# A change to a kernel

A Trainium2 kernel in raw Bass. Each change is traced through the code before it is run; then its result is given, and at the end why.

## The inputs

From the reference program:

~~~python
D_MODEL = 1024
BATCH = 1
SEQ = 2048
DEPTH = 1
HEAD_DIM = 64
MIX_WIDTH = D_MODEL
RWKV_WIDTH = MIX_WIDTH // 2
ATTN_WIDTH = MIX_WIDTH - RWKV_WIDTH
RWKV_HEADS = RWKV_WIDTH // HEAD_DIM
ATTN_Q_HEADS = ATTN_WIDTH // HEAD_DIM
ATTN_KV_HEADS = 2
ATTN_GROUP = ATTN_Q_HEADS // ATTN_KV_HEADS
DECAY_LORA = 64
ICLR_LORA = 64
GATE_LORA = 128
N_DIRS = 2
WINDOW = 128
BLOCK = 128
REL_BUCKETS = 32
REL_MAX_DIST = 128
D_FF = ((8 * D_MODEL // 3 + 127) // 128) * 128
CONV_WIDTH = 3
NORM_EPS = 1e-6
LNX_EPS = 64e-5
RWKV_SPLITS = [RWKV_WIDTH, 2 * RWKV_WIDTH, 3 * RWKV_WIDTH,
               3 * RWKV_WIDTH + DECAY_LORA, 3 * RWKV_WIDTH + DECAY_LORA + ICLR_LORA]
RWKV_COLS = 3 * RWKV_WIDTH + DECAY_LORA + ICLR_LORA + GATE_LORA
KV_COLS = ATTN_KV_HEADS * HEAD_DIM
ATTN_COLS = ATTN_WIDTH + 2 * KV_COLS
N_IN = RWKV_COLS + ATTN_COLS
kernel_name = "hybrid_rwkv7_swa_convglu_encoder"
_drawn_inputs = setup_inputs
def setup_inputs(seed: int = 0) -> dict:
    key = jax.random.key(seed)
    ks = jax.random.split(key, 26)
    L, C = DEPTH, RWKV_WIDTH
    nrm = lambda k, shape, s: jax.random.normal(k, shape, jnp.float32) * s
    return {
        "x": nrm(ks[0], (BATCH, SEQ, D_MODEL), 1.0),
        "g_mix": 1.0 + nrm(ks[1], (L, D_MODEL), 0.02),
        "w_in": nrm(ks[2], (L, D_MODEL, N_IN), D_MODEL ** -0.5),
        "mu_prev": jax.random.uniform(ks[3], (L, RWKV_COLS), jnp.float32, 0.0, 0.5),
        "mu_next": jax.random.uniform(ks[4], (L, RWKV_COLS), jnp.float32, 0.0, 0.5),
        "w0": jax.random.uniform(ks[5], (L, N_DIRS, C), jnp.float32, -6.5, -1.0),
        "w2": nrm(ks[6], (L, N_DIRS, DECAY_LORA, C), 0.1),
        "a0": nrm(ks[7], (L, N_DIRS, C), 0.3),
        "a2": nrm(ks[8], (L, N_DIRS, ICLR_LORA, C), 0.5 * ICLR_LORA ** -0.5),
        "g2": nrm(ks[9], (L, GATE_LORA, C), GATE_LORA ** -0.5),
        "k_k": 0.85 + nrm(ks[10], (L, C), 0.05),
        "k_a": 1.0 + nrm(ks[11], (L, C), 0.05),
        "r_k": nrm(ks[12], (L, RWKV_HEADS, HEAD_DIM), 0.1),
        "lnx_w": 1.0 + nrm(ks[13], (L, C), 0.02),
        "lnx_b": nrm(ks[14], (L, C), 0.01),
        "q_gain": 1.0 + nrm(ks[15], (L, HEAD_DIM), 0.02),
        "k_gain": 1.0 + nrm(ks[16], (L, HEAD_DIM), 0.02),
        "rel_bias": nrm(ks[17], (REL_BUCKETS, ATTN_Q_HEADS), 0.3),
        "sink": nrm(ks[18], (L, ATTN_Q_HEADS), 0.5),
        "w_out": nrm(ks[19], (L, MIX_WIDTH, D_MODEL), MIX_WIDTH ** -0.5),
        "g_ffn": 1.0 + nrm(ks[20], (L, D_MODEL), 0.02),
        "w_up": nrm(ks[21], (L, D_MODEL, 2 * D_FF), D_MODEL ** -0.5),
        "conv_w": nrm(ks[22], (L, CONV_WIDTH, 2 * D_FF), CONV_WIDTH ** -0.5),
        "conv_b": nrm(ks[23], (L, 2 * D_FF), 0.01),
        "w_down": nrm(ks[24], (L, D_FF, D_MODEL), D_FF ** -0.5),
    }
def setup_inputs(seed=0):
    import zlib
    import numpy as np
    out = dict(_drawn_inputs(seed))
    spreads = {}
    factors = {'g_mix': 3.504,
     'w2': 4.276,
     'lnx_w': 28.062,
     'lnx_b': 60.821,
     'q_gain': 8.0,
     'k_gain': 8.0,
     'rel_bias': 7.87,
     'sink': 8.0,
     'g_ffn': 12.647,
     'conv_b': 24.917}
    for name, (base, spread) in spreads.items():
        noise = np.random.default_rng([zlib.crc32(name.encode()), seed]).standard_normal(out[name].shape)
        drawn = base * np.exp(spread * noise) if base else spread * noise
        out[name] = __import__('jax').numpy.asarray(drawn.astype(out[name].dtype))
    for name, factor in factors.items():
        out[name] = (out[name] * factor).astype(out[name].dtype)
    return out
~~~

## The kernel

This version passes the check below. Parts that the changes do not touch are left out, as marked.

~~~python
from contextlib import ExitStack
import numpy as np
import concourse.bass as bass
from concourse import mybir
ALU = mybir.AluOpType
ACT = mybir.ActivationFunctionType
AX_X = mybir.AxisListType.X
F32 = mybir.dt.float32
F32R = mybir.dt.float32r
P = 128
T = 2048
DM = 1024
KD = DM // P
NT = 512
TN = T // NT
HD = 64
RW = 512
RU = RW // P
# ... lines 19 to 61 left out
def prime(eng, sems):
    for s in sems:
        eng.sem_inc(s, 1)
# ... lines 65 to 127 left out
def start_block(nc, K):
    with ExitStack() as ctx:
# ... lines 130 to 144 left out
        def loaded(eng, n):
            if n == 0:
                eng.wait_ge(S["const_in"], 32)
            eng.wait_ge(S[f"x_in{n}"], 16 * KD if n == 0 else 16)
# ... lines 149 to 188 left out
def attn_project_block(nc, K):
    with ExitStack() as ctx:
# ... lines 191 to 206 left out
        with nc.Block() as block:
# ... lines 208 to 214 left out
            def _(pe):
                def sums(g):
# ... lines 217 to 228 left out
                for m in range(QK + 1):
                    for n in range(TN):
# ... lines 231 to 243 left out
                        if 1 <= g <= VG:
                            sums(g - 1)
# ... lines 246 to 248 left out
            STEPS = TN - 1 + KD
            product_done = lambda g: g // TN * STEPS + (g % TN + 1 if g % TN < TN - 1 else STEPS)
            @block.scalar
            def _(act):
# ... lines 253 to 256 left out
                def split(m):
                    act.wait_ge(S["w_in"], 16 * m + 16)
                    for k in range(KD):
                        if m >= 1:
                            act.wait_ge(S["projected"], (m - 1) * STEPS + TN - 1 + k + 1)
# ... lines 262 to 305 left out
def end_phase(nc, sems):
    nc.clear_and_free_semaphores(list(sems.values()))
    nc.all_engine_barrier()
def attention_block(nc, K):
    HH = AH // 2
    with ExitStack() as ctx:
# ... lines 312 to 334 left out
        def wait(eng, name, value):
            if not isinstance(value, int) or value > 0:
                eng.wait_ge(S[name], value)
        def item(b, h):
            return (b, h) if h >= 0 else (b - 1, h + AH)
        def blocks(eng, body):
            body(0)
            body(1)
            with eng.Fori(2, NB - 1) as b:
                body(b)
            body(NB - 1)
        with nc.Block() as block:
# ... lines 347 to 360 left out
            def _(pe):
# ... lines 362 to 396 left out
                def slot(b, h, scores=True):
                    if scores:
                        score(b, h)
                    for lag, stage in ((2, turn), (3, weigh)):
                        if has(item(b, h - lag)[0]) and (scores or h - lag < 0):
                            stage(*item(b, h - lag))
# ... lines 403 to 408 left out
            def _(act):
                act.wait_ge(S["q_zeroed"], 1)
                def stage(b, j):
                    rows = slice(HD * j, HD * j + HD)
                    wait(act, "scored", b * AH - AH + HH * j + HH)
                    nc.scalar.activation(q_heads[rows, HH * j:HH * j + HH, :],
                                         K.qk[rows, 0:HH, bass.ds(b * P, P)], ACT.Copy,
                                         scale=HD ** -0.5).then_inc(S[f"q_staged{j}"], 1)
# ... lines 417 to 431 left out
                def body(b):
                    lo, hi = window(b)
                    for h in range(AH):
# ... lines 435 to 442 left out
                        if h == 1:
                            if has(b - 1):
                                sink_exp(b - 1, 1)
                                stage(b, 1)
                        if h == 5:
                            sink_exp(b, 0)
                            if not (isinstance(b, int) and b == NB - 1):
                                stage(b + 1, 0)
                        if h == 6 and has(b - 1):
                            copy_out(b - 1)
                stage(0, 0)
                stage(0, 1)
# ... lines 455 to 512 left out
def rwkv_project_block(nc, K):
    RKV = 3 * RU
    with ExitStack() as ctx:
# ... lines 516 to 530 left out
        with nc.Block() as block:
# ... lines 532 to 549 left out
            def pairs(eng, tile):
                for b in range(2):
                    tile(0, b, True, False)
                with eng.Fori(1, R_TILES // 2 - 1) as i:
# ... lines 554 to 634 left out
def gates_block(nc, K):
    CN = NT // L
    with ExitStack() as ctx:
# ... lines 638 to 652 left out
        done = lambda eng, name, n: eng.wait_ge(S[name], n + 2)
        free = lambda eng, name, n: eng.wait_ge(S[name], n + 1)
        def over(eng, body):
            with eng.Fori(0, TN // 2) as i:
# ... lines 657 to 750 left out
def recurrence_block(nc, K):
# ... lines 752 to 755 left out
    with ExitStack() as ctx:
# ... lines 757 to 819 left out
        def done(eng, name, d, c, j=0, per=1):
            eng.wait_ge(S[name][d], c * per + j + 2)
        def free(eng, name, d, c, j=0, per=1):
            eng.wait_ge(S[name][d], c * per + j + 1)
        def start_transpose(eng, tt, d, c):
            done(eng, "asb", d, c)
            eng.wait_ge(S["dm"][d], c * ND + 1)
            tt(DT[d][:, :, :], a_low[d][:, :, :], over_units(mask_of("pair_low2")), ALU.mult).then_inc(
                S["dt0"][d], 1)
            done(eng, "dt0", d, c)
            tt(DT[d][:, :, :], DT[d][:, :, :], over_units(K.const("ident")), ALU.add).then_inc(
                S["dt1"][d], 1)
        def chunks(eng, prep0, main):
            prep0(0)
            with eng.Fori(0, LAST) as c:
# ... lines 835 to 1111 left out
                        done(dve, "ab", d, c)
                        free(dve, "u", d, c)
                        tt(halves2(D[d]), twice(B1[:, :, 0:L]), blocks2(mask_of("pair_up2")),
                           ALU.mult).then_inc(S["d0"][d], 1)
                        done(dve, "d0", d, c)
                        tt(D[d][:, :, :], D[d][:, :, :], ident, ALU.add).then_inc(S["d1"][d], 1)
                        free(dve, "y", d, c)
                        tt(halves2(rb_bd[d]), twice(B1[:, :, L:]), blocks2(mask_of("incl2")),
                           ALU.mult).then_inc(S["rb"][d], 1)
                        done(dve, "ak", d, c)
                        tt(halves2(rk_bd[d]), twice(B2[:, :, L:]), blocks2(mask_of("incl2")),
                           ALU.mult).then_inc(S["rk"][d], 1)
                        free(dve, "x", d, c)
                        tt(halves2(ak_bd[d]), twice(B2[:, :, 0:L]), blocks2(mask_of("strict2")),
                           ALU.mult).then_inc(S["akb"][d], 1)
                        if d == 1:
                            start_transpose(dve, tt, d, c)
                    for d in range(2):
                        done(dve, "bt", d, c)
                        free(dve, "h", d, c)
                        nc.vector.tensor_copy(btok_bd[d][:, :, :], bank[d][1][:, :, :]).then_inc(
                            S["bb"][d], 1)
                    for l in range(ND):
                        for d in range(2):
                            done(dve, "dm", d, c, l, ND)
                            tt(D[d][:, :, :], bank[d][1][:, :, :], D[d][:, :, :], ALU.add).then_inc(
                                S["dup"][d], 1)
                        if l < NT_:
                            for d in range(2):
                                done(dve, "dtm", d, c, l, NT_)
                                tt(DT[d][:, :, :], bank[d][2][:, :, :], DT[d][:, :, :], ALU.add).then_inc(
                                    S["dtup"][d], 1)
                        if nxt:
                            for d in range(2):
                                if l == 0:
                                    prep_scan(c + 1, d)
                                if l == ND - 1:
                                    prep_scaled(c + 1, d)
                    for d in range(2):
                        done(dve, "u", d, c)
                        free(dve, "y", d, c)
                        tt(us[d][:, :, :], bank[d][0][:, :, :], xs[d][:, :, :], ALU.add).then_inc(S["uc"][d], 1)
                    for d in range(2):
                        done(dve, "y", d, c)
                        to = K.y[:, :, tokens(c, d)]
                        done(dve, "h", d, c)
                        tt(H[d][:, :, :], bank[d][1][:, :, :], H[d][:, :, :], ALU.add).then_inc(
                            S["h1"][d], 1)
                        for rows, cols in HALVES:
                            op = tt(to[rows], turn(bank[d][2][rows, :, cols], d), to[rows], ALU.add)
                        op.then_inc(S["y_add"][d], 1)
                        done(dve, "h1", d, c)
                        done(dve, "dec_live", d, c)
                        tt(H[d][:, :, :], H[d][:, :, :],
                           dec_live[d][:, :].unsqueeze(2).to_broadcast([P, RU, P]), ALU.mult).then_inc(
                            S["h2"][d], 1)
                def prep0(c):
                    for f in (prep_scan, prep_scaled):
                        for d in range(2):
                            f(c, d)
                chunks(dve, prep0, main)
        end_phase(nc, {(n, d): s[d] for n, s in S.items() for d in range(2)} | {"i": init})
def finish_rwkv_block(nc, K):
    STEPS = TN * RU
    with ExitStack() as ctx:
        sb = lambda n, s: ctx.enter_context(nc.sbuf_tensor("finish_" + n, s, F32))
        ps = lambda n, s: ctx.enter_context(nc.psum_tensor("finish_" + n, s, F32))
        S = semaphores(nc, ctx, "finish", [
            "mean", "square_mean", "dot", "gate", "centred", "norm0", "key3", "bonus", "with_bonus", "done",
            "squared", "log", "inv", "norm1", "key1", "key0", "key2", "attn_in", "w_in", "rkv_in0",
            "rkv_in1", "rest"])
        rkv = sb("rkv", [P, 2, NT // L, 3 * RU, L])
        icl = sb("icl", [P, 2, 2, NT // L, RU, L])
        g2 = sb("g2", [P, RW])
        yc, sq, inv, z, key, bonus = (sb(n, [P, 2, NT]) for n in ("yc", "sq", "inv", "z", "key", "bonus"))
        rest = sb("rest", [P, RU])
        p_mean, p_var, p_dot, p_gate = (ps(n, [P, 2, NT]) for n in ("p_mean", "p_var", "p_dot", "p_gate"))
        by_chunk = lambda ap: ap.rearrange("p (c t) -> p c t", t=L)
        def done(eng, name, g):
            if g >= 0:
# ... lines 1192 to 1197 stand in the diff
                        n, u = step // RU, step % RU
                        stage(step, step % 2, n, n % 2, u)
        toks = lambda n: slice(n * NT, (n + 1) * NT)
        loaded = lambda eng, n: eng.wait_ge(S[f"rkv_in{n % 2}"], 48 * (n // 2 + 1))
        with nc.Block() as block:
            @block.sync
            def _(sp):
                for n in range(TN):
                    at = slice(n * (NT // L), (n + 1) * (NT // L))
                    for name in ("bonus", "key3", "key2", "key0"):
                        done(sp, name, (n - 1) * RU - 1)
                    sp.dma_start(rkv[:, n % 2].rearrange("p c m t -> p c (m t)"),
                                 K.rkv.rearrange("c p m t -> p c (m t)")[:, at, :]).then_inc(
                        S[f"rkv_in{n % 2}"], 16)
                    for d in range(2):
                        g = GATES.index(f"iclr{d}") * RU * L
                        sp.dma_start(icl[:, n % 2, d].rearrange("p c m t -> p c (m t)"),
                                     K.gates.rearrange("c p m t -> p c (m t)")[:, at, g:g + RU * L]).then_inc(
                            S[f"rkv_in{n % 2}"], 16)
                    if n == 0:
                        sp.dma_start(g2[:, :], K.d["g2"]).then_inc(S["w_in"], 16)
                sp.dma_start(K.attn[:, :, :], K.attn_out).then_inc(S["attn_in"], 16)
                sp.wait_ge(S["attn_in"], 16)
            @block.tensor
            def _(pe):
                ones = K.const("heads_ones")
                def mean(g, b, n, nb, u):
                    done(pe, "centred", g - 2)
                    pe.matmul(p_mean[:, b], ones, K.y[:, u, toks(n)], start=True, stop=True).then_inc(
                        S["mean"], 1)
                def sums(g, b, n, nb, u):
                    done(pe, "squared", g)
                    done(pe, "log", g - 2)
                    pe.matmul(p_var[:, b], ones, sq[:, b], start=True, stop=True).then_inc(
                        S["square_mean"], 1)
                    done(pe, "key3", g)
                    done(pe, "bonus", g - 2)
                    pe.matmul(p_dot[:, b], ones, key[:, b], start=True, stop=True).then_inc(S["dot"], 1)
                    if g == 0:
                        pe.wait_ge(S["w_in"], 16)
# ... lines 1238 to 1244 stand in the diff
                act.wait_ge(S["rest"], 1)
                def key_and_square(g, b, n, nb, u):
                    done(act, "key0", g)
                    nc.scalar.activation(key[:, b], key[:, b], ACT.Identity, scale=K.vec("k_a", u),
                                         bias=rest[:, u:u + 1]).then_inc(S["key1"], 1)
                    done(act, "centred", g)
                    done(act, "square_mean", g - 2)
                    nc.scalar.activation(sq[:, b], yc[:, b], ACT.Square).then_inc(S["squared"], 1)
                def inverse_root(g, b, n, nb, u):
                    done(act, "square_mean", g)
                    done(act, "norm0", g - 2)
                    nc.scalar.activation(inv[:, b], p_var[:, b], ACT.Ln, scale=1.0 / HD,
                                         bias=K.vec("ln_eps")).then_inc(S["log"], 1)
                    done(act, "log", g)
                    nc.scalar.activation(inv[:, b], inv[:, b], ACT.Exp, scale=-0.5).then_inc(S["inv"], 1)
                def affine(g, b, n, nb, u):
# ... lines 1261 to 1267 stand in the diff
                def iclr_sum(g, b, n, nb, u):
                    loaded(pool, n)
                    done(pool, "dot", g - 2)
                    tt(by_chunk(key[:, b]), icl[:, nb, 0, :, u, :], icl[:, nb, 1, :, u, :],
                       ALU.add).then_inc(S["key0"], 1)
                def times_k(g, b, n, nb, u):
# ... lines 1274 to 1293 stand in the diff
                    done(dve, "inv", g)
# ... lines 1295 to 1311 stand in the diff
    with ExitStack() as ctx:
        sb = lambda n, s, t=F32: ctx.enter_context(nc.sbuf_tensor("out_" + n, s, t))
        S = semaphores(nc, ctx, "out", ["w_in0", "w_in1", "x_in", "w_hi", "w_lo", "mix_hi", "mix_lo",
                                        "summed", "added", "saved"])
        w = sb("w", [P, 2, 2, KD, P])
        w_hi = sb("w_hi", [P, 2, 2, P], F32R)
        w_lo = sb("w_lo", [P, 2, 2, P], F32R)
        mix_hi = sb("mix_hi", [P, 2, T], F32R)
        mix_lo = sb("mix_lo", [P, 2, T], F32R)
        xt = sb("xt", [P, 2, T])
        p_o = ctx.enter_context(nc.psum_tensor("out_p", [P, 2, TN, NT], F32))
        mix = lambda k: K.y[:, k] if k < RU else K.attn[:, k - RU]
        steps = [(mp, k) for mp in range(MP) for k in range(KD)]
        with nc.Block() as block:
            @block.sync
            def _(sp):
                def save(mp):
                    for i in range(2):
                        sp.wait_ge(S["added"], (2 * mp + i + 1) * TN)
                        sp.dma_start(K.x2_dram[2 * mp + i], K.x2[:, 2 * mp + i]).then_inc(S["saved"], 16)
                for mp in range(MP):
                    if mp >= 2:
                        sp.wait_ge(S["w_lo"], (mp - 1) * KD)
                    for i in range(2):
                        sp.dma_start(w[:, mp % 2, i], K.d["w_out"][2 * mp + i]).then_inc(
                            S[f"w_in{mp % 2}"], 16)
                    if mp >= 1:
                        save(mp - 1)
                    sp.dma_start(xt[:, :, :], K.d["xT"][:, 2 * mp:2 * mp + 2, :]).then_inc(S["x_in"], 16)
                save(MP - 1)
                sp.wait_ge(S["saved"], 16 * KD)
            @block.tensor
            def _(pe):
                for g, (mp, k) in enumerate(steps):
                    b = g % 2
                    pe.wait_ge(S["w_lo"], g + 1)
                    pe.wait_ge(S["mix_lo"], g + 1)
                    for i in range(2):
                        for n in range(TN):
                            if k == 0 and mp >= 1:
                                pe.wait_ge(S["added"], ((mp - 1) * 2 + i) * TN + n + 1)
                            toks = slice(n * NT, (n + 1) * NT)
                            product(pe, p_o[:, i, n], w_hi[:, b, i], w_lo[:, b, i], mix_hi[:, b, toks],
                                    mix_lo[:, b, toks], k == 0, k == KD - 1).then_inc(S["summed"], 1)
            SUMS = 2 * TN
            @block.scalar
            def _(act):
                for g, (mp, k) in enumerate(steps):
                    b = g % 2
                    if g >= 2:
                        act.wait_ge(S["summed"], (g - 1) * SUMS)
                    act.wait_ge(S[f"w_in{mp % 2}"], 32 * (mp // 2 + 1))
                    nc.scalar.copy(w_hi[:, b], w[:, mp % 2, :, k]).then_inc(S["w_hi"], 1)
                    nc.scalar.copy(mix_hi[:, b], mix(k)).then_inc(S["mix_hi"], 1)
            @block.vector
            def _(dve):
                def split(g):
                    mp, k = steps[g]
                    b = g % 2
                    dve.wait_ge(S["w_hi"], g + 1)
                    nc.vector.tensor_tensor(w_lo[:, b], w[:, mp % 2, :, k], w_hi[:, b].bitcast(F32),
                                            ALU.subtract).then_inc(S["w_lo"], 1)
                    dve.wait_ge(S["mix_hi"], g + 1)
                    nc.vector.tensor_tensor(mix_lo[:, b], mix(k), mix_hi[:, b].bitcast(F32),
                                            ALU.subtract).then_inc(S["mix_lo"], 1)
                split(0)
                for g, (mp, k) in enumerate(steps):
                    if g + 1 < len(steps):
                        split(g + 1)
                    if k == KD - 1:
                        dve.wait_ge(S["x_in"], 16 * (mp + 1))
                        for i in range(2):
                            for n in range(TN):
                                dve.wait_ge(S["summed"], g * SUMS + i * TN + n + 1)
                                toks = slice(n * NT, (n + 1) * NT)
                                nc.vector.tensor_tensor(K.x2[:, 2 * mp + i, toks], p_o[:, i, n], xt[:, i, toks],
                                                        ALU.add).then_inc(S["added"], 1)
        end_phase(nc, S)
def second_norm_block(nc, K):
    with ExitStack() as ctx:
# ... lines 1392 to 1396 left out
        programs = norm_programs(K, S, lambda k, n: K.x2[:, k, n * NT:(n + 1) * NT], lambda eng, n: None,
# ... lines 1398 to 1409 left out
def up_block(nc, K):
    with ExitStack() as ctx:
# ... lines 1412 to 1426 left out
        def pairs(eng, body):
            with eng.Fori(0, FT - 1) as j:
                body(j, False)
            body(FT - 1, True)
        with nc.Block() as block:
# ... lines 1432 to 1451 left out
            def _(pe):
                prime(pe, [S[n] for n in by_pe])
                def body(j, last):
                    for half, c in enumerate("gv"):
# ... lines 1456 to 1465 left out
            def _(act):
# ... lines 1467 to 1474 left out
                def body(j, last):
                    for half, c in enumerate("gv"):
# ... lines 1477 to 1492 left out
            def _(dve):
# ... lines 1494 to 1502 left out
                def body(j, last):
                    for half, c in enumerate("gv"):
# ... lines 1505 to 1525 left out
def down_block(nc, K):
    SLOTS = FT // 2
    with ExitStack() as ctx:
# ... lines 1529 to 1543 left out
        def quarters(eng, body):
            with eng.Fori(0, TN - 1) as n:
# ... lines 1546 to 1738 left out
~~~

## The check

Each version is built for the chip and then run in the instruction-level simulator with its race detector on. The run must end, and the outputs must be finite and agree with the reference within bounds. A version can fail by a data race, a semaphore race, a deadlock, NaN or inf, wrong values, a read of memory that it has not written, or a refusal by the build. The simulator fills memory that was never written with NaN and refuses most reads of bytes that still belong to an earlier tile. The race detector takes semaphore waits and drains, with what follows from them, as order. Queue order serves between TensorE's matmuls and transposes, except in the row-tile case below; on another engine it does not order a compute instruction's write after an earlier compute instruction's read, whatever the distance. It also counts as data races, when nothing orders them, two engines on one PSUM bank and 32-partition quadrant, reads included; two matmuls from different row tiles of one tiling mode into one bank and quadrant; and two Pool instructions in which different Q7 cores both read or both write the same 16 partitions, the cores being counted from each operand's start partition. A wait on an engine's compute instruction covers its earlier compute instructions. Most reads of SBUF or PSUM bytes last written under another tensor's name are refused, padding included.

## Change 1, to the kernel above

~~~diff
--- before.py
+++ after.py
@@ -1192,6 +1192,13 @@
                 eng.wait_ge(S[name], g + 1)
         def steps(eng, *stages):
             for g in range(STEPS + len(stages) - 1):
+                for lag, stage in reversed(list(enumerate(stages))):
+                    if 0 <= g - lag < STEPS:
+                        step = g - lag
+                        n, u = step // RU, step % RU
+                        stage(step, step % 2, n, n % 2, u)
+        def stepsA(eng, *stages):
+            for g in range(STEPS + len(stages) - 1):
                 for lag, stage in enumerate(stages):
                     if 0 <= g - lag < STEPS:
                         step = g - lag
@@ -1238,7 +1245,7 @@
                     done(pe, "done", g - 2)
                     pe.matmul(p_gate[:, b], g2[:, u * P:(u + 1) * P], K.xg[:, toks(n)], start=True,
                               stop=True).then_inc(S["gate"], 1)
-                steps(pe, mean, sums)
+                stepsA(pe, mean, sums)
             @block.scalar
             def _(act):
                 act.preload_act_table_set("natural_log_exp_and_others")
@@ -1261,7 +1268,7 @@
                     done(act, "norm0", g)
                     nc.scalar.activation(z[:, b], z[:, b], ACT.Identity, scale=K.vec("lnx_w", u),
                                          bias=K.vec("lnx_b", u)).then_inc(S["norm1"], 1)
-                steps(act, key_and_square, inverse_root, affine)
+                stepsA(act, key_and_square, inverse_root, affine)
             @block.gpsimd
             def _(pool):
                 tt = nc.gpsimd.tensor_tensor
@@ -1274,20 +1281,20 @@
                     done(pool, "key1", g)
                     tt(by_chunk(key[:, b]), by_chunk(key[:, b]), rkv[:, nb, :, RU + u, :],
                        ALU.mult).then_inc(S["key2"], 1)
-                steps(pool, iclr_sum, times_k)
+                stepsA(pool, iclr_sum, times_k)
             @block.vector
             def _(dve):
                 nc.vector.tensor_scalar(rest[:, :], K.vec("k_a"), -2.0, 2.0, ALU.mult, ALU.add).then_inc(
                     S["rest"], 1)
                 tt = nc.vector.tensor_tensor
                 stt = nc.vector.scalar_tensor_tensor
-                def centre_and_key(g, b, n, nb, u):
+                def centre(g, b, n, nb, u):
                     done(dve, "mean", g)
                     done(dve, "squared", g - 2)
                     done(dve, "norm0", g - 2)
                     stt(out=yc[:, b], in0=p_mean[:, b], scalar=-1.0 / HD, in1=K.y[:, u, toks(n)],
                         op0=ALU.mult, op1=ALU.add).then_inc(S["centred"], 1)
-                def bonus_and_norm(g, b, n, nb, u):
+                def key_and_norm(g, b, n, nb, u):
                     done(dve, "key2", g)
                     stt(out=by_chunk(key[:, b]), in0=by_chunk(key[:, b]), scalar=K.vec("r_k", u),
                         in1=rkv[:, nb, :, u, :], op0=ALU.mult, op1=ALU.mult).then_inc(S["key3"], 1)
@@ -1295,17 +1302,17 @@
                     done(dve, "with_bonus", g - 2)
                     done(dve, "done", g - 2)
                     tt(z[:, b], yc[:, b], inv[:, b], ALU.mult).then_inc(S["norm0"], 1)
+                def bonus_and_gate(g, b, n, nb, u):
                     done(dve, "dot", g)
                     tt(by_chunk(bonus[:, b]), by_chunk(p_dot[:, b]), rkv[:, nb, :, 2 * RU + u, :],
                        ALU.mult).then_inc(S["bonus"], 1)
-                def gated(g, b, n, nb, u):
                     done(dve, "bonus", g)
                     done(dve, "norm1", g)
                     tt(z[:, b], z[:, b], bonus[:, b], ALU.add).then_inc(S["with_bonus"], 1)
                     done(dve, "with_bonus", g)
                     done(dve, "gate", g)
                     tt(K.y[:, u, toks(n)], z[:, b], p_gate[:, b], ALU.mult).then_inc(S["done"], 1)
-                steps(dve, centre_and_key, bonus_and_norm, gated)
+                steps(dve, centre, key_and_norm, bonus_and_gate)
         end_phase(nc, S)
 def out_project_block(nc, K):
     MP = KD // 2
~~~

### Trace

1. The hunks in order.
 - Hunk 1: `steps` now walks its stages with `reversed(list(enumerate(stages)))`. The old body, with plain `enumerate(stages)`, is kept as `stepsA`. Indices `step`, `step % 2`, `n`, `n % 2`, `u` keep their formulas.
 - Hunk 2: TensorE calls `stepsA(pe, mean, sums)`; it touches p_mean, p_var, p_dot and p_gate.
 - Hunk 3: ScalarE calls `stepsA(act, key_and_square, inverse_root, affine)`; key, sq, inv, z.
 - Hunk 4: Pool calls `stepsA(pool, iclr_sum, times_k)`; key, icl, rkv.
 - Hunk 5: on VectorE `centre_and_key` is renamed `centre`, and `bonus_and_norm` becomes `key_and_norm`. Their bodies at the start are unchanged.
 - Hunk 6: the `dot` wait and the bonus product move from the lag 1 stage to the lag 2 stage, now `bonus_and_gate`. VectorE calls `steps(dve, centre, key_and_norm, bonus_and_gate)`, the reversed walk. Semaphores touched: dot, bonus, norm1, with_bonus, gate, done.

2. Hunk 1, helper semantics. `STEPS = TN * RU` = 4 * 4 = 16. With three stages the loop makes 18 trips. Under `stepsA`, trip g issues lag 0 for step g, then lag 1 for g-1, then lag 2 for g-2. Under `steps`, trip g issues lag 2 for g-2, lag 1 for g-1, then lag 0 for g. The guard `0 <= g - lag < STEPS` is the same, so every stage runs 16 times in ascending order. The wait is `if g >= 0: eng.wait_ge(S[name], g + 1)`, so item g needs g+1 increments. Each stage does one `then_inc(..., 1)` per name and item, so the counts are consistent.

3. Hunks 2 to 4. `stepsA` is textually the old `steps`, so the programs of TensorE, ScalarE and Pool keep their instruction order. Only VectorE changes its order. The question for every semaphore is then whether the other engines still get what they need from VectorE in time.

4. First trips of the four programs by hand.
 - VectorE trip 0: lags 2 and 1 are out of range; `centre(0)` waits mean >= 1 and gives centred = 1.
 - VectorE trip 1: `key_and_norm(0)`, then `centre(1)`.
 - VectorE trip 2: `bonus_and_gate(0)`, `key_and_norm(1)`, `centre(2)`.
 - ScalarE trip 0: `key_and_square(0)`. Trip 1: `key_and_square(1)`, then `inverse_root(0)`.
 - Pool trip 0: `iclr_sum(0)`. Trip 1: `iclr_sum(1)`, `times_k(0)`.
 - TensorE trip 0: `mean(0)`. Trip 1: `mean(1)`, `sums(0)`.

5. Progress of step item 0. TensorE `mean(0)` has no wait from `done(pe, "centred", -2)` and gives mean = 1. VectorE `centre(0)` runs: centred = 1. Pool `iclr_sum(0)` gives key0 = 1 after the loads. ScalarE `key_and_square(0)` passes key0 >= 1 and gives key1 = 1, passes `done(act, "centred", 0)` with centred = 1 and gives squared = 1. Pool `iclr_sum(1)` has no dot wait (g-2 = -1) and gives key0 = 2; `times_k(0)` passes key1 >= 1 and gives key2 = 1. TensorE `mean(1)` needs only centred of item -1, so mean = 2.

6. VectorE trip 1, `key_and_norm(0)`. `done(dve, "key2", 0)` passes with key2 = 1, and the product gives key3 = 1. The next line is `done(dve, "inv", g)`, that is inv >= 1. Who raises inv? Only ScalarE's `inverse_root`, by the Exp with `.then_inc(S["inv"], 1)`. TensorE meanwhile finishes `sums(0)`: squared >= 1 and key3 >= 1 hold, so square_mean = 1 and dot = 1. `inverse_root(0)` therefore has its input ready; the remaining question is whether ScalarE reaches it.

7. ScalarE trip 1. `key_and_square(1)` comes before `inverse_root(0)` because `stepsA` takes lag 0 first. It passes key0 >= 2 and gives key1 = 2. Then it meets `done(act, "centred", g)` with g = 1, that is centred >= 2. The second increment of centred comes from `centre(1)`. In VectorE's program `centre(1)` stands after `key_and_norm(0)` in trip 1, and VectorE is waiting there for inv >= 1. So:
 - VectorE waits inv >= 1 before `centre(1)`;
 - ScalarE waits centred >= 2 before `inverse_root(0)`.
Each wait is satisfied only by an instruction behind the other. Could an engine pass its own wait? The Trainium skill's PSUM page says the ScalarE and VectorE queues are strict FIFO, so neither skips ahead.

8. Could another increment open either wait? The names "centred" and "inv" are raised at one place each in the printed block, and no `prime` on them is printed. `done` uses g+1 here, unlike the primed blocks' n+2. The body of `semaphores` is left out, but a passing scheme in which done means g+1 starts from zero. TensorE and Pool only read centred, key1 and similar names. The cycle stands. In the old order `centre(1)` preceded the lag 1 stage of item 0, which is what released ScalarE.

9. Hunk 6 for ordering. `bonus_and_gate(g)` waits dot(g) before the bonus product and bonus(g) before the sum. TensorE's `done(pe, "bonus", g - 2)` guards p_dot[:, b], and in `sums(g)` item g-2's bonus is at VectorE trip g, ahead of `key_and_norm(g-1)` there. The reuse of z[:, b] in `key_and_norm(g)` waits with_bonus(g-2) and done(g-2), both issued in earlier trips. No additional fault appears, and these places lie behind the stuck point.

10. Is a race possible before the stop? Accesses reached are p_mean[:, 0] read after mean(0), p_mean[:, 1] written by `mean(1)`. Each half is 512 fp32 = 2 KiB, one bank, so the halves are distinct banks. The write of yc[:, 0] and read by Square are ordered by centred. The chain key0, key1, key2, key3 orders the four writers of key[:, 0], and `pe.matmul(p_dot[:, b], ...)` follows key3. icl and rkv are read after `loaded`, directly or through the chain. Nothing unordered is met before the block. No operand or size changed, so the build has no new operand to refuse.

11. Weighing. The reversed walk on VectorE alone places the wait for inv(0) ahead of centred(1), while ScalarE's unchanged order places centred(1) ahead of inv(0). This is met in trip 1 on every schedule and needs no timing luck. The remaining hunks raise nothing that could come sooner. The forecast is a deadlock between VectorE and ScalarE in `finish_rwkv_block`.

Verdict before the run: it deadlocks (chance of passing: 2 in 100).

### Result

The version deadlocked.

~~~text
DeadlockException: Deadlock detected!
simulate(): machine quiescent with 30 timeline(s) still parked — deadlock:
  core 0 I-5843: parked on SemWait { wait: SyncWait { sync_type: semaphore, id: 107, ant_name: Some("finish_bonus"), wait_mode: sem_ge_imm, wait_value: Some(4), wait_reg: None }, receive_overhead_ns: 0 }
  core 0 I-5870: parked on SemWait { wait: SyncWait { sync_type: semaphore, id: 110, ant_name: Some("finish_squared"), wait_mode: sem_ge_imm, wait_value: Some(2), wait_reg: None }, receive_overhead_ns: 29 }
  core 0 I-6023: parked on SemWait { wait: SyncWait { sync_type: semaphore, id: 104, ant_name: Some("finish_centred"), wait_mode: sem_ge_imm, wait_value: Some(2), wait_reg: None }, receive_overhead_ns: 8 }
[cut]
~~~

## Trying a fix

Step 7 found it: `finish_centred` 2 is ScalarE's in `key_and_square(1)`; `finish_squared` 2 is TensorE's, `finish_bonus` 4 sync's, both downstream. VectorE's `inv` line is cut away. ScalarE must issue `inverse_root(0)` first; walking it reversed keeps VectorE's new order.

~~~diff
--- before.py
+++ after.py
@@ -1269,5 +1269,5 @@
                     nc.scalar.activation(z[:, b], z[:, b], ACT.Identity, scale=K.vec("lnx_w", u),
                                          bias=K.vec("lnx_b", u)).then_inc(S["norm1"], 1)
-                stepsA(act, key_and_square, inverse_root, affine)
+                steps(act, key_and_square, inverse_root, affine)
             @block.gpsimd
             def _(pool):
~~~

In trip g ScalarE now issues `affine(g-2)`, `inverse_root(g-1)`, `key_and_square(g)`. The first two need norm0 from VectorE's trip g-1 and square_mean, which TensorE raises before it waits for key3(g-1). So inv(g-1) precedes centred(g), and no cycle remains. Counts and buffers stay the same; every g-2 reuse wait still stands with its write. The residual risk is a second cycle through Pool's `dot` wait, but that needs only key3(g-2) and earlier work. Chance of passing: 94 in 100.

The patched version passed the check.

The pass confirms that `steps(act, ...)` breaks the cycle, and it bears out the forecast that Pool's `dot` wait closes no second one; the patched version was not run on a chip. The patch cures the fault. It gives up ScalarE's issue of `key_and_square(g)` ahead of `inverse_root(g-1)`. "ScalarE must issue `inverse_root(0)` first" is too strong: `centre(1)` ahead of `key_and_norm(0)` also breaks it, but takes back the walk.

## Why change 1 failed

The deciding rule comes from the code: each wait is met only by an instruction behind the other engine's wait. Before the change, `centre(1)` stood ahead of VectorE's wait for inv(0), so ScalarE could pass its own wait and reach `inverse_root(0)`. The Trainium skill's PSUM page calls both queues strict FIFO, so a chip would hang too; not run.

The trace in hindsight. The forecast of the trace was right. Steps 6 and 7 decided it, and they hold. Step 1 counts six hunks, but the diff has five: the Pool call and the renames on VectorE share the fourth. Step 10 listed the accesses incompletely: `mean(2)` on p_mean[:, 0] and `iclr_sum(2)` on key[:, 0] are also reached, ordered by centred(0) and dot(0). Step 8 rested on the left-out body of `semaphores` for the zero start; the unmet wait of ScalarE supports it. No race was reported before the stop, and the patched version, which runs to the end, passed with the bonus product in the lag 2 stage, as step 9 expected.

To carry over. When the stage order of a software pipeline changes on one engine, walk the trips of every engine that exchanges semaphores with it until each stage and each reuse wait has come up. Check that no stage moved later is needed by a partner's stage standing ahead of the increment now awaited.
